# A change to a kernel

A Trainium2 kernel in raw Bass for eight cores. Each change is traced through the code before it is run; then its result is given, and at the end why.

## The inputs

From the reference program:

~~~python
D_MODEL = 1024
BATCH = 8
SEQ = 4096
DEPTH = 2
DEC_BATCH = 2
DEC_SEQ = 16384
MIX_WIDTH = D_MODEL
ATT_WIDTH = MIX_WIDTH // 2
MLSTM_WIDTH = MIX_WIDTH - ATT_WIDTH
ATT_HEADS = 4
ATT_VDIM = ATT_WIDTH // ATT_HEADS
ATT_QKDIM = ATT_VDIM // 2
MLSTM_HEADS = 4
MLSTM_DH = MLSTM_WIDTH // MLSTM_HEADS
N_GATES = 4 * MLSTM_HEADS
CONV_W = 5
FFN_HIDDEN = ((8 * D_MODEL + 3 * 256 - 1) // (3 * 256)) * 256
Q_BLOCK = 128
CHUNK = 128
EPS = 1e-6
ATT_QK_COLS = ATT_HEADS * 2 * ATT_QKDIM
IN_COLS = 2 * ATT_QK_COLS + ATT_WIDTH + 4 * MLSTM_WIDTH + N_GATES
SPLIT_POINTS = (
    ATT_QK_COLS,
    2 * ATT_QK_COLS,
    2 * ATT_QK_COLS + ATT_WIDTH,
    2 * ATT_QK_COLS + ATT_WIDTH + 2 * MLSTM_WIDTH,
    2 * ATT_QK_COLS + ATT_WIDTH + 3 * MLSTM_WIDTH,
    2 * ATT_QK_COLS + ATT_WIDTH + 4 * MLSTM_WIDTH,
)
def setup_inputs(seed: int = 0) -> dict:
    key = jax.random.key(seed)
    ks = jax.random.split(key, 16)
    f32 = jnp.float32
    def nrm(k, shape, s):
        return s * jax.random.normal(k, shape, f32)
    x_prompt = jax.random.normal(ks[0], (BATCH, SEQ, D_MODEL), f32)
    x_sample = jax.random.normal(ks[1], (DEC_BATCH, DEC_SEQ, D_MODEL), f32)
    norm1_w = 1.0 + nrm(ks[2], (DEPTH, D_MODEL), 0.01)
    w_in = nrm(ks[3], (DEPTH, D_MODEL, IN_COLS), D_MODEL ** -0.5)
    f_base = jnp.linspace(3.0, 6.0, MLSTM_HEADS, dtype=f32)
    b_gate = jnp.concatenate(
        [nrm(ks[4], (DEPTH, 2 * MLSTM_HEADS), 0.1),
         jnp.concatenate([f_base, f_base])[None, :] + nrm(ks[5], (DEPTH, 2 * MLSTM_HEADS), 0.1)],
        axis=-1)
    conv_w = nrm(ks[6], (DEPTH, CONV_W, 2 * MLSTM_WIDTH), CONV_W ** -0.5)
    conv_b = nrm(ks[7], (DEPTH, 2 * MLSTM_WIDTH), 0.01)
    lam = nrm(ks[8], (DEPTH, 4, ATT_QKDIM), 0.1)
    att_norm_w = 1.0 + nrm(ks[9], (DEPTH, ATT_VDIM), 0.01)
    mlstm_norm_w = 1.0 + nrm(ks[10], (DEPTH, MLSTM_HEADS, MLSTM_DH), 0.01)
    w_out = nrm(ks[11], (DEPTH, MIX_WIDTH, D_MODEL), MIX_WIDTH ** -0.5)
    norm2_w = 1.0 + nrm(ks[12], (DEPTH, D_MODEL), 0.01)
    w_ffn_in = nrm(ks[13], (DEPTH, D_MODEL, 2 * FFN_HIDDEN), D_MODEL ** -0.5)
    w_ffn_out = nrm(ks[14], (DEPTH, FFN_HIDDEN, D_MODEL), FFN_HIDDEN ** -0.5)
    final_norm_w = 1.0 + nrm(ks[15], (D_MODEL,), 0.01)
    return {"x_prompt": x_prompt, "x_sample": x_sample, "norm1_w": norm1_w, "w_in": w_in,
            "b_gate": b_gate, "conv_w": conv_w, "conv_b": conv_b, "lam": lam,
            "att_norm_w": att_norm_w, "mlstm_norm_w": mlstm_norm_w, "w_out": w_out,
            "norm2_w": norm2_w, "w_ffn_in": w_ffn_in, "w_ffn_out": w_ffn_out,
            "final_norm_w": final_norm_w}
~~~

## The kernel

This version passes the check below. Parts that the changes do not touch are left out, as marked.

~~~python
import math
from contextlib import ExitStack
import numpy as np
import ml_dtypes
import concourse.bass as bass
import concourse.mybir as mybir
from concourse.bass_utils import run_bass_kernel_spmd
F32 = mybir.dt.float32
BF16 = mybir.dt.bfloat16
AF = mybir.ActivationFunctionType
ALU = mybir.AluOpType
AX = mybir.AxisListType
D = 1024
FF = 2816
EPS = 1e-6
# ... lines 16 to 21 left out
class Prog:
# ... lines 23 to 34 left out
    def add(self, eng, fn, r=(), w=(), dma=False):
        deps = set(self.pending[eng])
        self.pending[eng] = set()
        for b in r:
            t = self.lastw.get(b)
            if t is not None:
                deps.add(t)
        for b in w:
            t = self.lastw.get(b)
            if t is not None:
                deps.add(t)
            for e2, i2 in self.rd_e.get(b, {}).items():
                deps.add(('e', e2, i2))
            for t2 in self.rd_d.get(b, ()):
                deps.add(t2)
        idx = len(self.ops[eng])
        if dma:
            n = self.ndma[eng]
            self.ndma[eng] += 1
            tok = ('d', eng, n)
            if n >= NSLOT:
                deps.add(('d', eng, n - NSLOT))
        else:
            tok = ('e', eng, idx)
        deps = {t for t in deps
                if not (t[0] == 'e' and t[1] == eng and not dma and (eng == 'pe' or not SAME_SYNC))}
        for b in r:
            if dma:
                self.rd_d.setdefault(b, []).append(tok)
            else:
                self.rd_e.setdefault(b, {})[eng] = idx
        for b in w:
            self.lastw[b] = tok
            self.rd_e[b] = {}
            self.rd_d[b] = []
        self.ops[eng].append([fn, deps, tok, False])
        return tok
# ... lines 72 to 86 left out
    def emit(self, block):
# ... lines 88 to 93 left out
        last = {e: 0 for e in self.engs}
# ... lines 95 to 106 left out
        def run(e, eo):
# ... lines 108 to 122 left out
            if e == 'sp':
                for q in ('sp', 'pool'):
                    n = self.ndma[q]
                    for k in range(max(0, n - NSLOT), n):
                        kk, s, v = semval(('d', q, k))
                        if waited.get(kk, 0) < v:
                            eo.wait_ge(s, v)
                            waited[kk] = v
                for q in self.engs:
                    if q != 'sp' and last[q] > 0:
                        eo.wait_ge(self.esem[q], last[q])
        @block.tensor
        def _(eo):
            run('pe', eo)
        @block.scalar
        def _(eo):
            run('act', eo)
        @block.vector
        def _(eo):
            run('dve', eo)
        @block.gpsimd
        def _(eo):
            run('pool', eo)
        @block.sync
        def _(eo):
            run('sp', eo)
def build(seq_lens, dbg=False, att_full=False, nlayers=2):
# ... lines 150 to 184 left out
    for si_, S_ in enumerate(seq_lens):
        o_ = _Scr()
        sfx = "_%d" % si_
        o_.qT = dscr("s_qT" + sfx, [4, 128, S_], BF16)
        o_.kT = dscr("s_kT" + sfx, [4, 128, S_], BF16)
        o_.Vx = dscr("s_Vx" + sfx, [S_, 4, 129], BF16)
        o_.MVx = dscr("s_MVx" + sfx, [S_, 4, 129], BF16)
        o_.MO = dscr("s_MO" + sfx, [S_, 512], F32)
        o_.CB = dscr("s_CB" + sfx, [S_ // 128, 128, 516], BF16)
        o_.mqT = dscr("s_mqT" + sfx, [512, S_], BF16)
        o_.mkT = dscr("s_mkT" + sfx, [512, S_], BF16)
        o_.mixT = dscr("s_mixT" + sfx, [1024, S_], BF16)
        o_.X1 = dscr("s_X1" + sfx, [S_, D], F32)
        SCS.append(o_)
    cur = [SCS[0]]
    with ExitStack() as st:
        P = Prog(nc, st)
        arena = st.enter_context(nc.sbuf_tensor("arena", [128, ACOLS], F32))
        psq = st.enter_context(nc.psum_tensor("psq", [128, 4, 512], F32))
        ps = [psq[:, i, :] for i in range(4)] + \
             [st.enter_context(nc.psum_tensor("ps%d" % i, [128, 512], F32))[:, :] for i in range(4, 8)]
        block = st.enter_context(nc.Block())
        def V(off, n, dt=F32, pat=None, **kw):
            ap = arena[:, off:off + n]
            if dt is BF16:
                ap = ap.bitcast(BF16)
            if pat:
                ap = ap.rearrange(pat, **kw)
            return ap
        def psb(i):
# ... lines 215 to 220 stand in the diff
            P.add('pe', lambda e: e.transpose(out, in_, ident), r, w)
        def act(out, in_, func, r=(), w=(), **kw):
            P.add('act', lambda e: e.activation(out=out, in_=in_, func=func, **kw), r, w)
        def cp(eng, out, in_, r=(), w=()):
            if eng == 'act':
                P.add('act', lambda e: e.copy(out=out, in_=in_), r, w)
            else:
                P.add(eng, lambda e: e.tensor_copy(out=out, in_=in_), r, w)
        def ts(eng, out, in0, s1, s2, op0, op1=None, r=(), w=()):
            if op1 is None:
                P.add(eng, lambda e: e.tensor_scalar(out=out, in0=in0, scalar1=s1, scalar2=None, op0=op0), r, w)
            else:
                P.add(eng, lambda e: e.tensor_scalar(out=out, in0=in0, scalar1=s1, scalar2=s2, op0=op0, op1=op1), r, w)
        def tt(eng, out, in0, in1, op, r=(), w=()):
            P.add(eng, lambda e: e.tensor_tensor(out=out, in0=in0, in1=in1, op=op), r, w)
        def stt(eng, out, in0, scalar, in1, op0, op1, r=(), w=()):
            P.add(eng, lambda e: e.scalar_tensor_tensor(out=out, in0=in0, scalar=scalar, in1=in1, op0=op0, op1=op1), r, w)
        def gather(out, src, i, w):
# ... lines 239 to 247 stand in the diff
        nw2 = V(o, 16); o += 16
        cwt = V(o, 80); o += 80
        cbt = V(o, 16); o += 16
        fnwb = V(o, 1024); o += 1024
        bgb = V(o, 32); o += 32
# ... lines 253 to 259 stand in the diff
        anwb = V(o, 256); o += 256
        mnwb = V(o, 1024); o += 1024
        assert o <= PH
# ... lines 263 to 271 left out
        ident_b = cbf[:, 0:128]
# ... lines 273 to 294 left out
        P.barrier()
# ... lines 296 to 304 left out
        P.barrier()
        def phase1(l, jobs):
# ... lines 307 to 311 left out
            xt = [V(b + i * 4096, 4096, F32, "p (s d) -> p s d", s=4) for i in range(2)]; b += 8192
            xn = [V(b + i * 512, 512, BF16) for i in range(2)]; b += 1024
            hT = [V(b + i * 2048, 2048, BF16, "p (c t) -> p c t", c=8) for i in range(2)]; b += 4096
            junk = V(b, 512, BF16); b += 512
            smv = V(b, 16); b += 16
# ... lines 317 to 329 left out
            for S, xin, scr, rot in jobs:
                for s_ in range(S // 512):
                    work.append((S, xin, scr, rot, s_))
# ... lines 333 to 339 stand in the diff
                cnt['ev'] += 1
                return 'dve' if cnt['ev'] % 3 == 0 else 'act'
            def loadx(w):
                S, xin, scr, rot, s_ = work[w]
                xb = w % 2
                if rot:
                    for sub in range(4):
                        gather(xt[xb][:, sub, :], xin, s_ * 4 + sub, ['xt%d' % xb])
                else:
                    dma('sp', xt[xb], xin[s_ * 512:(s_ + 1) * 512, :].rearrange("(s p) d -> p s d", p=128), w=['xt%d' % xb])
            def normA(w, nsub=4):
                xb = w % 2
                xk = 'xt%d' % xb
# ... lines 353 to 376 stand in the diff
                S, xin, scr, rot, s_ = work[w]
                n = S // 512
                nown = QS // 512 if rot else n
                p, q = w % 3, (w - 1) % 3
                lo = 0 if s_ <= nown else 4
                keys = [('pb', p, k) for k in range(lo, 8)]
                seam = rot and s_ * 512 % QS == 0
                mk = qmk[:, s_ * 512 // QS:s_ * 512 // QS + 1] if seam else 1.0
                if s_ > 0:
                    pk_ = [('pb', q, k) for k in range(lo, 8)]
                    ts('dve', PB[q][:, lo:8, 514:516], PB[p][:, lo:8, 2:4], mk, None, ALU.mult, r=keys, w=[('hr', q)])
# ... lines 388 to 400 left out
            def conv(w, blk):
                a = cnt['acc'] % 3
                cnt['acc'] += 1
                c0 = (l * 8 + blk) * 5
                p = w % 3
                rk = [('pb', p, blk), ('hl', p), ('hr', p)]
                ts('dve', acc[a], PB[p][:, blk, 0:512], cwt[:, c0:c0 + 1], None, ALU.mult, r=rk, w=[('acc', a)])
                for k in range(1, 5):
                    stt('dve', acc[a], PB[p][:, blk, k:k + 512], cwt[:, c0 + k:c0 + k + 1], acc[a], ALU.mult, ALU.add,
                        r=rk + [('acc', a)], w=[('acc', a)])
                silus.append((w, blk, a))
                if len(silus) > 1:
                    silu(*silus.pop(0))
            def silu(w, blk, a):
                S, xin, scr, rot, s_ = work[w]
                t0 = s_ * 512
                oi = cnt['ob'] % 3
# ... lines 418 to 437 left out
            def mains(w, cv):
                S, xin, scr, rot, s_ = work[w]
                xb = w % 2
                t0 = s_ * 512
                own = s_ < (QS // 512 if rot else S // 512)
                edge = rot and s_ == QS // 512
                hk = [('hT', xb, sub) for sub in range(4)]
                p = w % 3
                sq_ = 'pool' if w == 0 else 'sp'
                def wk(c0, n):
                    if w > 0:
# ... lines 449 to 458 stand in the diff
                    cp(evac_eng(), PB[p][:, blk, 2:2 + nt], ps[bk][:, 0:nt], r=[('ps', bk)], w=[('pb', p, blk)])
                halo(w)
                if w + 1 < NW:
                    normA(w + 1)
                for cb_ in range(0 if own else 4, 8):
                    bk = group(w, cb_ * 128, 128, wk, True, hk=hk)
                    fi = cnt['fo'] % 4
                    cnt['fo'] += 1
                    eng = evac_eng()
                    if cb_ < 4:
                        cp(eng, fo[fi], ps[bk][:, :], r=[('ps', bk)], w=[('fo', fi)])
                        dma(sq_, scr.qT[cb_, :, t0:t0 + 512], fo[fi], r=[('fo', fi)])
                    else:
                        if eng == 'act':
                            act(fo[fi], ps[bk][:, :], AF.Copy, r=[('ps', bk)], w=[('fo', fi)], scale=0.125)
                        else:
                            ts('dve', fo[fi], ps[bk][:, :], 0.125, None, ALU.mult, r=[('ps', bk)], w=[('fo', fi)])
# ... lines 476 to 486 stand in the diff
                        bk = group(w, col0, 512, wk, False, sub=sub, hk=hk)
                        src = ps[bk][:, :]
                        if which == 'av':
                            cp(evac_eng(), vt[i2][:, :, 0:128], src.rearrange("p (h e) -> p h e", h=4),
                               r=[('ps', bk), ('vt1', i2)], w=[('vt', i2)])
                            dma(sq_, scr.Vx[tk:tk + 128, :, :], vt[i2], r=[('vt', i2)])
                        elif which == 'mv':
                            cp(evac_eng(), mvt[i2][:, :, 0:128], src.rearrange("p (h e) -> p h e", h=4),
                               r=[('ps', bk), ('mvt1', i2)], w=[('mvt', i2)])
                            dma(sq_, scr.MVx[tk:tk + 128, :, :], mvt[i2], r=[('mvt', i2)])
                            conv_some(1)
                        else:
                            act(og[i2], src, AF.Tanh, r=[('ps', bk)], w=[('og', i2)], scale=0.5)
                            stt('dve', mot, og[i2], 1.0, mnwb[:, l * 512:(l + 1) * 512], ALU.add, ALU.mult,
                                r=[('og', i2)], w=['mot'])
                            dma(sq_, scr.MO[tk:tk + 128, :], mot, r=['mot'])
# ... lines 503 to 510 stand in the diff
                own = s_ < (QS // 512 if rot else S // 512)
                return [(w, blk) for blk in (range(8) if own else range(4, 8))]
            def prehalo(w):
                normA(w, 1)
                normX(w, 0)
                normT(w, 0, hTm, 'hTm')
# ... lines 517 to 525 left out
            def weights(c0, n):
                last_ = max(([6, 7, 8, 9, 10, 11, 0, 1, 2, 3, 4, 5, 12, 13, 14, 15].index(sl)
                             for sl in range(c0 // 225, (c0 + n - 1) // 225 + 1)))
                while wtodo and len(wdone) < last_ + 2:
# ... lines 530 to 532 left out
                    sk = 'stg%d' % i
                    dma('sp', stg[i], wv[:, :, sl * 225:(sl + 1) * 225], w=[sk])
                    for ch in range(8):
                        o_, i_ = Wb[:, ch, sl * 225:(sl + 1) * 225], stg[i][:, ch, :]
# ... lines 537 to 552 left out
            for i in range(2):
                P.add('dve', lambda e, a=vt[i][:, :, 128:129]: e.memset(a, 1.0), [], [('vt1', i)])
                P.add('dve', lambda e, a=mvt[i][:, :, 128:129]: e.memset(a, 1.0), [], [('mvt1', i)])
            for sub in range(4):
                normX(0, sub)
                normT(0, sub, *hdst(0, sub))
# ... lines 559 to 570 stand in the diff
        def key_tiles(h, qt, NKT, rot):
            if att_full:
                return list(range(NKT))
            dmin = 40.0 / SLOPES[h]
            if rot:
                lo = int(math.floor((qt * 512 - dmin) / 128.0))
                hi = int(math.floor((qt * 512 + 511 + dmin) / 128.0))
                return sorted({k % NKT for k in range(lo, hi + 1)})
            lo = max(0, int(math.floor((qt * 512 - dmin) / 128.0)))
            hi = min(NKT - 1, int(math.floor((qt * 512 + 511 + dmin) / 128.0)))
            return list(range(lo, hi + 1))
        def phase_att(l, jobs):
            SM = max(S for S, _, _ in jobs)
            b = PH
            NKM = SM // 128
            kTs = V(b, SM, BF16, "p (m t) -> p m t", m=2); b += SM
            Vs = V(b, (NKM * 129 + 1) // 2, BF16)[:, 0:NKM * 129].rearrange("p (k e) -> p k e", k=NKM); b += (NKM * 129 + 1) // 2
# ... lines 588 to 594 stand in the diff
            ot = [V(b + i * 256, 256, BF16) for i in range(2)]; b += 512
            sm = V(b, 32); b += 32
            gen = mlstm_gen(l, b, jobs)
            accreg = [(4 + (a // 3), (a % 3) * 129) for a in range(8)]
            KCH = min([2048] + [S for S, _, _ in jobs])
            tiles = [(j, h, qt) for j, (S, rot, _) in enumerate(jobs) for h in range(4)
                     for qt in range((QS if rot else S) // 512)]
            kt_of = [key_tiles(h, qt, jobs[j][0] // 128, jobs[j][1]) for j, h, qt in tiles]
            first_use, last_use = {}, {}
            for n, (j, h, qt) in enumerate(tiles):
# ... lines 605 to 608 left out
            def load_k(j, h, ch):
                c0 = ch * KCH
                S, rot, scr = jobs[j]
# ... lines 612 to 615 left out
            def load_v(j, h, ch):
                c0 = ch * KCH
                S, rot, scr = jobs[j]
# ... lines 619 to 625 left out
            def load_q(n):
                j, h, qt = tiles[n]
                S, rot, scr = jobs[j]
                t0 = qt * 512
# ... lines 630 to 641 left out
            def stageA(g):
                n, i, kt, _ = steps[g]
                j, h, qt = tiles[n]
# ... lines 645 to 670 left out
            def stageB(g):
                b0 = (g % 2) * 2
                act(pT2[g % 3], psq[:, b0:b0 + 2, :], AF.Exp, r=[('ps', b0), ('ps', b0 + 1)],
                    w=[('pT', g % 3, 0), ('pT', g % 3, 1)])
            def stageC(g):
                n, i, kt, cnt = steps[g]
                for m in range(2):
                    for sub in range(4):
                        bk, c0 = accreg[m * 4 + sub]
                        a_ = m * 4 + sub
# ... lines 681 to 720 stand in the diff
            load_q(0)
            for hc in loads_at.get(-1, []):
# ... lines 723 to 726 left out
            for g in range(NS):
                n, i, kt, cnt = steps[g]
                stageB(g)
                if g + 2 < NS:
                    stageA(g + 2)
                stageC(g)
# ... lines 733 to 749 stand in the diff
        def mlstm_gen(l, b, jobs, dry=False):
            if dry:
                for S, rot, scr in jobs:
                    NC = S // 128
                    NCO = QS // 128 if rot else NC
                    for _ in range(7 + 3 * (NC - 1) + 8 * NCO + 3 * (NC - NCO) + 2):
                        yield
                return
            NCM = max(S for S, _, _ in jobs) // 128
            def A(n, dt=F32, pat=None, **kw):
                nonlocal b
                v = V(b, n, dt, pat, **kw)
                b += n
                return v
            def A2(n, dt=F32, pat=None, **kw):
                return [A(n, dt, pat, **kw) for _ in range(2)]
            EXM = [[A(NCM * 4) for _ in range(4)] for _ in range(2)]
            qc = A2(256, BF16, "p (h t) -> p h t", h=4)
            kc = A2(256, BF16, "p (h t) -> p h t", h=4)
            vx = A2(258, BF16, "p (h e) -> p h e", h=4)
            mo = A2(512, F32, "p (h e) -> p h e", h=4)
            cbl = A2(258, BF16, "p (h e) -> p h e", h=4)
            vs1 = A2(258, BF16, "p (h e) -> p h e", h=4)
            smk = A2(256, BF16, "p (h j) -> p h j", h=4)
# ... lines 774 to 790 stand in the diff
            for S, rot, scr in jobs:
                NC = S // 128
                NCO = QS // 128 if rot else NC
                G = scr.Gs
                EX = [[EXM[d][k][:, 0:NC * 4].rearrange("p (c h) -> p c h", h=4) for k in range(4)] for d in range(2)]
                lf = [lfm[d][:, 0:NC * 4].rearrange("p (c h) -> p c h", h=4) for d in range(2)]
                for d in range(2):
                    fg = G[:, :, 8 + 4 * d:12 + 4 * d]
                    lk = 'm_mst'
                    stt('dve', lf[d], fg, -1.0, fg, ALU.mult, ALU.max, r=[], w=[lk])
                    act(lf[d], lf[d], AF.Exp, r=[lk], w=[lk], scale=-1.0)
# ... lines 802 to 804 left out
                for d in range(2):
                    ig = G[:, :, 4 * d:4 * d + 4]
                    lk = 'm_mst'
                    xk = [('m_ex', d, k) for k in range(4)]
# ... lines 809 to 818 left out
                    for k in range(4):
                        act(EX[d][k], EX[d][k], AF.Exp, r=[xk[k]], w=[xk[k]])
                for d in (1, 0):
# ... lines 822 to 825 left out
                    P.add('pool', lambda e, d=d: e.memset(Cst[d], 0.0), [], ck)
                    if d == 0 and not rot:
                        P.add('pool', lambda e: e.memset(Cb[0], 0.0), [], [('m_Cb', 0)])
                    x = [('m_ex', d, k) for k in range(4)]
# ... lines 830 to 846 stand in the diff
                            mm(pk[:, i * 129:(i + 1) * 129], kk[:, h, :], vx[bi][:, h, :], True, True,
                               r=['m_kk', ('m_vx', bi)], w=[B7])
                        for i in range(2):
                            h = half * 2 + i
                            stt('dve', Cst[d][:, h, :], Cst[d][:, h, :], EX[d][3][:, c, h:h + 1], pk[:, i * 129:(i + 1) * 129],
                                ALU.mult, ALU.add, r=[('m_C', d, h), x[3], B7], w=[('m_C', d, h)])
                    def tail1(c):
                        act(dd[:, 20:24], dd[:, 16:20], AF.Ln, r=['m_ss'], w=['m_ln'])
                        act(dd[:, 24:28], dd[:, 20:24], AF.Exp, r=['m_ln'], w=['m_rs'], scale=-0.5)
# ... lines 856 to 865 stand in the diff
                    load(0)
                    for ii, c in enumerate(order):
                        bi = ii % 2
# ... lines 869 to 871 left out
                        if rot and c % NCO == (0 if d == 0 else NCO - 1):
                            k_ = (c // NCO + d) % 4
                            ts('dve', Cst[d], Cst[d], qmk[:, k_:k_ + 1], None, ALU.mult, r=ck, w=ck)
                            if own and d == 0:
                                cp('pool', Cb[0], Cst[0], r=ck, w=[('m_Cb', 0)])
# ... lines 877 to 908 left out
                        for e_ in range(2):
                            cs, csk = (Cb[0], ('m_Cb', 0)) if e_ == 0 else (cbl[bi], ('m_cbl', bi))
                            for half in range(2):
# ... lines 912 to 925 left out
                                if e_ == 1 and half == 1:
                                    for f_ in range(2):
                                        stt('dve', dd[:, 4 * f_:4 * f_ + 4].unsqueeze(2), nd[f_][:, :, 128:129], -1.0,
                                            nd[f_][:, :, 128:129], ALU.mult, ALU.max,
                                            r=[('m_nd', f_, 0), ('m_nd', f_, 1)], w=[('m_dd', f_)])
                                    ts('dve', dd[:, 0:8], dd[:, 0:8], 1.0, None, ALU.max,
                                       r=[('m_dd', 0), ('m_dd', 1)], w=[('m_dd', 0), ('m_dd', 1)])
                                    P.add('dve', lambda e: e.reciprocal(out=dd[:, 8:16], in_=dd[:, 0:8]),
                                          [('m_dd', 0), ('m_dd', 1)], ['m_rd'])
                                    for f_ in range(2):
                                        tt('pool', hh[f_], nd[f_][:, :, 0:128], bc(dd[:, 8 + 4 * f_:12 + 4 * f_], 128), ALU.mult,
                                           r=[('m_nd', f_, 0), ('m_nd', f_, 1), 'm_rd'], w=[('m_hh', f_)])
                                yield
                        kstage(bi, c)
# ... lines 940 to 951 stand in the diff
                        if c == NCO - 1:
# ... lines 953 to 958 stand in the diff
            Wo = V(b, 4096, BF16, "p (c n) -> p c n", c=8); b += 4096
            W1 = V(b, 22528, BF16, "p (c n) -> p c n", c=8); b += 22528
            W2 = V(b, 11264, BF16, "p (c n) -> p c n", c=22); b += 11264
            sb0 = b
            xt, mx, hT = [], [], []
            for i in range(2):
                xt.append(V(b, 2048, F32, "p (s d) -> p s d", s=2)); b += 2048
                mx.append(V(b, 1024, BF16, "p (c t) -> p c t", c=8)); b += 1024
                hT.append(V(b, 1024, BF16, "p (c t) -> p c t", c=8)); b += 1024
            aT = V(b, 2816, BF16, "p (c t) -> p c t", c=22); b += 2816
            xn = [V(b + i * 512, 512, BF16) for i in range(2)]; b += 1024
            sg = [V(b + i * 256, 256) for i in range(3)]; b += 768
            smv = V(b, 16); b += 16
# ... lines 972 to 991 left out
            def weights(upto):
                while nit[0] < min(upto, len(items)):
                    src, dst, c0, n0, nch, wd, sc, key, sl = items[nit[0]]
                    i = nit[0] % 4
                    nit[0] += 1
                    sk = stgk[i]
                    st_ = stgv[i].rearrange("p (c n) -> p c n", c=nch)
                    dma('sp', st_, src, w=sk)
                    for q in range(1024 // 256):
                        ch, hf = q * 256 // wd, q * 256 % wd
                        o_ = dst[:, c0 + ch, n0 + hf:n0 + hf + 256]
                        i_ = st_[:, ch, hf:hf + 256]
                        eng = 'pool' if (nit[0] * 4 + q) % 3 == 0 else 'dve'
                        kk_ = (key, c0 + ch, (n0 + hf) // 256)
                        if sc is None:
                            cp(eng, o_, i_, r=sk, w=[kk_])
                        else:
                            ts(eng, o_, i_, sc[:, l * 8 + c0 + ch:l * 8 + c0 + ch + 1], None, ALU.mult, r=sk, w=[kk_])
            def wkey(key, ch, col0, n):
# ... lines 1011 to 1017 stand in the diff
            for S, xin, xout, final, scr_, rot in jobs:
                for it in range((QS if rot else S) // 256):
                    work.append((it, xin, xout, final, scr_, rot))
            def load(w):
                it, xin, xout, final, scr_, rot = work[w]
                p, t0 = w % 2, it * 256
                if rot:
                    for sub in range(2):
                        gather(xt[p][:, sub, :], xin, it * 2 + sub, [('xt', p, sub, 0), ('xt', p, sub, 1)])
# ... lines 1027 to 1030 left out
            def outproj(w):
                p = w % 2
                for sub in range(2):
                    for n in range(2):
# ... lines 1035 to 1037 left out
                               ch == 0, ch == 7, r=[('mx', p)] + (
                                   wkey('Wo', ch, n * 512, 512) if w == 0 else []), w=[('ps', bk)])
                        tt('dve', xt[p][:, sub, n * 512:(n + 1) * 512], xt[p][:, sub, n * 512:(n + 1) * 512], ps[bk][:, :],
# ... lines 1041 to 1052 stand in the diff
                    sumsq(p, sub, 4 * p + sub)
                rstd(4 * p, ('rs', p))
                for sub in range(2):
                    ts('dve', xn[sub], xt[p][:, sub, :], smv[:, 4 * p + sub:4 * p + sub + 1], None, ALU.mult,
# ... lines 1057 to 1069 stand in the diff
                bk = nbank()
                for half in range(2):
                    for ch in range(8):
                        mm(ps[bk][:, half * 256:half * 256 + 256], W1[:, ch, half * FF + j * 128:half * FF + (j + 1) * 128],
                           hT[p][:, ch, :], ch == 0, ch == 7, r=hk + (wkey(('W1', half * FF), ch, half * FF + j * 128, 128) if w == 0 else []),
                           w=[('ps', bk)])
                act(sg[j % 3], ps[bk][:, 0:256], AF.Silu, r=[('ps', bk)], w=[('sg', j % 3)])
                tt('dve', aT[:, j, :], sg[j % 3], ps[bk][:, 256:512], ALU.mult, r=[('sg', j % 3), ('ps', bk)],
                   w=[('aT', j)])
            def down(w, sub, n):
# ... lines 1080 to 1085 left out
                tt('dve', xt[p][:, sub, n * 512:(n + 1) * 512], xt[p][:, sub, n * 512:(n + 1) * 512], ps[bk][:, :],
                   ALU.add, r=[('ps', bk), ('xt', p, sub, n)], w=[('xt', p, sub, n)])
            def finish(w):
                it, xin, xout, final, scr_, rot = work[w]
                p, t0 = w % 2, it * 256
# ... lines 1091 to 1099 stand in the diff
                    for sub in range(2):
                        stt('dve', xt[p][:, sub, :], xt[p][:, sub, :], smv[:, 8 + sub:9 + sub], fnwb, ALU.mult, ALU.mult,
                            r=[('xt', p, sub, 0), ('xt', p, sub, 1), ('rsf', 0), ('ss', 8), ('ss', 9)],
                            w=[('xt', p, sub, 0), ('xt', p, sub, 1)])
                dma('pool', xout[t0:t0 + 256, :].rearrange("(s p) d -> p s d", p=128), xt[p],
                    r=[('xt', p, sub, n) for sub in range(2) for n in range(2)])
            NW = len(work)
# ... lines 1107 to 1110 left out
            trans(0)
            for w in range(NW):
                if 0 < w < NW - 1:
                    load(w + 1)
                for j in range(10):
                    if w == 0:
                        weights(8 + (j // 4 + 1) * 8 + 3)
                    up(w, j)
# ... lines 1119 to 1124 stand in the diff
                    up(w, j)
                if w == 0 and NW > 1:
                    load(1)
# ... lines 1128 to 1135 stand in the diff
                    trans(1)
                finish(w)
            P.barrier()
        for l in range(nlayers):
# ... lines 1140 to 1142 left out
            if l > 0:
                load_aux()
                P.barrier()
# ... lines 1146 to 1168 left out
    for s, sg in enumerate((1.0, -1.0)):
# ... lines 1170 to 1188 left out
    for s, sg in enumerate((1.0, -1.0)):
# ... lines 1190 to 1224 left out
def kernel(x_prompt, x_sample, norm1_w, w_in, b_gate, conv_w, conv_b, lam, att_norm_w, mlstm_norm_w,
# ... lines 1226 to 1228 left out
    B, S, _ = x_prompt.shape
    DB, DS, _ = x_sample.shape
    n = 8
    key = (S, DS)
    if key not in _CACHE:
# ... lines 1234 to 1252 left out
~~~

## The check

Each version is built for the chip and then run in the instruction-level simulator with its race detector on. The run must end, and the outputs must be finite and agree with the reference within bounds. A version can fail by a data race, a semaphore race, a deadlock, NaN or inf, wrong values, a read of memory that it has not written, or a refusal by the build. The simulator fills memory that was never written with NaN and refuses most reads of bytes that still belong to an earlier tile.

## Change 1, to the kernel above

~~~diff
--- before.py
+++ after.py
@@ -215,6 +215,8 @@
             return ps[i][:, :].bitcast(BF16)
         def dma(q, out, in_, r=(), w=()):
             P.add(q, lambda e: e.dma_start(out=out, in_=in_), r, w, dma=True)
+        def dmaT(out, in_, r=(), w=()):
+            P.add('sp', lambda e: e.dma_start_transpose(out=out, in_=in_), r, w, dma=True)
         def mm(out, lhsT, rhs, start, stop, r=(), w=()):
             P.add('pe', lambda e: e.matmul(out, lhsT=lhsT, rhs=rhs, start=start, stop=stop), r, w)
         def tr(out, in_, ident, r=(), w=()):
@@ -239,9 +241,10 @@
             P.add('pool', lambda e: e.indirect_dma_start(
                 out=out, out_offset=None, in_=src,
                 in_offset=bass.IndirectOffsetOnAxis(ap=gidx[:, i:i + 1], axis=0)), [], w, dma=True)
-        def rsqrt_chain(v, n, key):
-            act(v, v, AF.Sqrt, r=[key], w=[key])
-            P.add('dve', lambda e: e.reciprocal(out=v, in_=v), [key], [key])
+        def rsqrt(v, keys):
+            ts('dve', v, v, EPS, None, ALU.add, r=keys, w=keys)
+            act(v, v, AF.Sqrt, r=keys, w=keys)
+            P.add('dve', lambda e: e.reciprocal(out=v, in_=v), keys, keys)
         o = 0
         cbf = V(o, 320, BF16); o += 320
         nw1 = V(o, 16); o += 16
@@ -253,7 +256,7 @@
         nlam = V(o, 8); o += 8
         zer = V(o, 8, BF16); o += 8
         gidx = V(o, seq_lens[1] // 128).bitcast(mybir.dt.int32); o += seq_lens[1] // 128
-        qmk = V(o, 4); o += 4
+        qmk = V(o, 4); o += 8
         PH3 = o
         cf = V(o, 1536); o += 1536
         lamb = V(o, 512); o += 512
@@ -333,7 +336,7 @@
             NW = len(work)
             cnt = {'bank': 0, 'ev': 0, 'fo': 0, 'ob': 0, 'acc': 0}
             def nbank():
-                k = 2 + cnt['bank'] % 6
+                k = cnt['bank'] % 8
                 cnt['bank'] += 1
                 return k
             def evac_eng():
@@ -353,24 +356,16 @@
                 c0 = xb * 4
                 for sub in range(nsub):
                     c = c0 + sub
-                    act(junk, xt[xb][:, sub, :], AF.Square, r=[xk], w=['junk', ('ss', c)], accum_out=smv[:, c:c + 1])
-                sk = [('ss', c0 + i) for i in range(nsub)]
-                v = smv[:, c0:c0 + nsub]
-                ts('dve', v, v, 1.0 / D, EPS, ALU.mult, ALU.add, r=sk, w=sk)
-                act(v, v, AF.Sqrt, r=sk, w=sk)
-                P.add('dve', lambda e: e.reciprocal(out=v, in_=v), sk, sk)
+                    act(junk, xt[xb][:, sub, :], AF.Square, r=[xk], w=['junk', ('ss', c)], scale=1.0 / 32,
+                        accum_out=smv[:, c:c + 1])
+                rsqrt(smv[:, c0:c0 + nsub], [('ss', c0 + i) for i in range(nsub)])
             def normX(w, sub):
                 c = w % 2 * 4 + sub
                 nb = sub % 2
                 act(xn[nb], xt[w % 2][:, sub, :], AF.Copy, r=['xt%d' % (w % 2), ('ss', c)], w=[('xn', nb)],
                     scale=smv[:, c:c + 1])
             def normT(w, sub, dst, dk):
-                nb = sub % 2
-                pb = psb(nb)
-                for ch in range(8):
-                    tr(pb[:, ch * 128:(ch + 1) * 128], xn[nb][:, ch * 128:(ch + 1) * 128], ident_b,
-                       r=[('xn', nb)], w=[('ps', nb)])
-                cp('dve', dst, pb.rearrange("p (c t) -> p c t", c=8), r=[('ps', nb)], w=[dk])
+                dmaT(dst, xn[sub % 2], r=[('xn', sub % 2)], w=[dk])
             def hdst(w, sub):
                 return hT[w % 2][:, :, sub * 128:(sub + 1) * 128], ('hT', w % 2, sub)
             def halo(w):
@@ -449,10 +444,15 @@
                         return []
                     weights(c0, n)
                     return [('Wb', sl, ch) for sl in range(c0 // 225, (c0 + n - 1) // 225 + 1) for ch in range(8)]
+                last = w + 1 == NW
                 def conv_some(n):
-                    for _ in range(n):
+                    for _ in range(2 * n if last else n):
                         if cv:
                             conv(*cv.pop(0))
+                def ahead(sub):
+                    if not last:
+                        normX(w + 1, sub)
+                        normT(w + 1, sub, *hdst(w + 1, sub))
                 for blk in (range(8) if own or edge else range(4, 8)):
                     nt = 2 if blk < 4 and not own else 512
                     bk = group(w, 1536 + blk * 128, 128, wk, True, nt=nt, hk=hk)
@@ -476,11 +476,13 @@
                         dma(sq_, scr.kT[cb_ - 4, :, t0:t0 + 512], fo[fi], r=[('fo', fi)])
                     if cb_ % 2 == 1:
                         conv_some(1)
+                    if cb_ in (5, 7):
+                        ahead(cb_ // 2 - 2)
                 for sub in range(4):
                     tk = t0 + sub * 128
                     i2 = sub % 2
-                    if w + 1 < NW:
-                        normX(w + 1, sub)
+                    if sub < 2:
+                        ahead(sub + 2)
                     for which, col0 in (('av', 1024), ('mv', 2560), ('mo', 3072)):
                         if which == 'mo' and not own:
                             continue
@@ -503,8 +505,8 @@
                     bk = group(w, 3584, 16, wk, False, sub=sub, hk=hk)
                     tt('dve', scr.Gs[:, s_ * 4 + sub, :], ps[bk][:, 0:16], bgb[:, l * 16:(l + 1) * 16], ALU.add,
                        r=[('ps', bk)], w=[('Gs', w, sub)])
-                    if w + 1 < NW:
-                        normT(w + 1, sub, *hdst(w + 1, sub))
+                    if last:
+                        conv_some(1)
                 conv_some(len(cv))
             def convs(w):
                 S, xin, scr, rot, s_ = work[w]
@@ -559,12 +561,10 @@
             fetch(1)
             for w in range(NW):
                 fetch(w + 2)
-                mains(w, convs(w - 1) if w > 0 else [])
+                mains(w, (convs(w - 1) if w > 0 else []) + (convs(w) if w + 1 == NW else []))
                 if w + 2 < NW and work[w + 2][3] and work[w + 2][4] == 0:
                     prehalo(w + 2)
                     loadx(w + 2)
-            for c_ in convs(NW - 1):
-                conv(*c_)
             while silus:
                 silu(*silus.pop(0))
             P.barrier()
@@ -588,7 +588,7 @@
             qx = [V(b + i * 1024, 1024, BF16, "p (s m t) -> p s m t", s=2, m=2) for i in range(2)]; b += 2048
             pT2 = [V(b + i * 512, 512, BF16, "p (m t) -> p m t", m=2) for i in range(3)]
             pT = [[pT2[i][:, m, :] for m in range(2)] for i in range(3)]; b += 1536
-            ov = [V(b, 1032, F32, "p (a e) -> p a e", a=8)] * 2; b += 1032
+            ov = V(b, 1032, F32, "p (a e) -> p a e", a=8); b += 1032
             av = V(b, 512, F32, "p (a e) -> p a e", a=4); b += 512
             av2 = V(b, 512, F32, "p (a e) -> p a e", a=4); b += 512
             obf = [V(b + i * 256, 256, BF16, "p (a e) -> p a e", a=4) for i in range(2)]; b += 512
@@ -681,40 +681,38 @@
                         mm(ps[bk][:, c0:c0 + 129], pT[g % 3][m][:, sub * 128:(sub + 1) * 128], Vs[:, kt, :],
                            i == 0 and a_ % 3 == 0, i == cnt - 1 and (a_ % 3 == 2 or a_ == 7),
                            r=[('pT', g % 3, m), ('Vs', kt * 128 // KCH)], w=[('acc', bk)])
-            def epi1(n):
-                o_ = ov[n % 2]
+            ovk = [('ov', 0, 4), ('ov', 0, 5), ('ov', 0, 6)]
+            def epiA(n):
                 for bk in range(4, 7):
                     na = 3 if bk < 6 else 2
-                    cp('dve', o_[:, (bk - 4) * 3:(bk - 4) * 3 + na, :],
+                    cp('dve', ov[:, (bk - 4) * 3:(bk - 4) * 3 + na, :],
                        ps[bk][:, 0:na * 129].rearrange("p (a e) -> p a e", a=na),
                        r=[('acc', bk)], w=[('ov', 0, bk)])
-                ovk = [('ov', 0, 4), ('ov', 0, 5), ('ov', 0, 6)]
-                P.add('dve', lambda e: e.reciprocal(out=sm[:, 0:8].unsqueeze(2), in_=o_[:, :, 128:129]), ovk, ['rinv'])
+            def epiB(n):
+                P.add('dve', lambda e: e.reciprocal(out=sm[:, 0:8].unsqueeze(2), in_=ov[:, :, 128:129]), ovk, ['rinv'])
                 ts('dve', sm[:, 8:12], sm[:, 4:8], nlam[:, l:l + 1], None, ALU.mult, r=['rinv'], w=['rl'])
-                tt('dve', av, o_[:, 0:4, 0:128], sm[:, 0:4].unsqueeze(2).to_broadcast([128, 4, 128]), ALU.mult,
+                tt('dve', av, ov[:, 0:4, 0:128], sm[:, 0:4].unsqueeze(2).to_broadcast([128, 4, 128]), ALU.mult,
                    r=ovk + ['rinv'], w=['av'])
-                tt('dve', av2, o_[:, 4:8, 0:128], sm[:, 8:12].unsqueeze(2).to_broadcast([128, 4, 128]), ALU.mult,
+            def epiC(n):
+                tt('dve', av2, ov[:, 4:8, 0:128], sm[:, 8:12].unsqueeze(2).to_broadcast([128, 4, 128]), ALU.mult,
                    r=ovk + ['rl'], w=['av2'])
                 tt('dve', av, av, av2, ALU.add, r=['av', 'av2'], w=['av'])
                 tt('pool', av2, av, av, ALU.mult, r=['av'], w=['av2'])
+            def epiD(n):
                 P.add('dve', lambda e: e.tensor_reduce(out=sm[:, 16:20], in_=av2, axis=AX.X, op=ALU.add), ['av2'], ['ssq'])
                 ts('dve', sm[:, 16:20], sm[:, 16:20], 1.0 / 128, EPS, ALU.mult, ALU.add, r=['ssq'], w=['ssq'])
-            def epi2(n):
+            def epiL(n):
                 act(sm[:, 20:24], sm[:, 16:20], AF.Ln, r=['ssq'], w=['lnq'])
                 act(sm[:, 24:28], sm[:, 20:24], AF.Exp, r=['lnq'], w=['rsq'], scale=-0.5)
-                for sub in range(4):
-                    stt('dve', obf[n % 2][:, sub, :], av[:, sub, :], sm[:, 24 + sub:25 + sub],
-                        anwb[:, l * 128:(l + 1) * 128], ALU.mult, ALU.mult, r=['av', 'rsq'], w=[('obf', n % 2)])
-            def epi3(n):
+            def epiE(n, sub):
+                stt('dve', obf[n % 2][:, sub, :], av[:, sub, :], sm[:, 24 + sub:25 + sub],
+                    anwb[:, l * 128:(l + 1) * 128], ALU.mult, ALU.mult, r=['av', 'rsq'], w=[('obf', n % 2)])
+            def epiF(n):
+                dmaT(ot[n % 2].rearrange("p (a q) -> p a q", a=4), obf[n % 2].rearrange("p a e -> p (a e)"),
+                     r=[('obf', n % 2)], w=[('ot', n % 2)])
+            def epiG(n):
                 j, h, qt = tiles[n]
-                t0 = qt * 512
-                oi = n % 2
-                pb = psb(7)
-                for sub in range(4):
-                    tr(pb[:, sub * 128:(sub + 1) * 128], obf[oi][:, sub, :], ident_b,
-                       r=[('obf', oi)], w=[('ps', 7)])
-                cp('dve', ot[oi], pb[:, 0:512], r=[('ps', 7)], w=[('ot', oi)])
-                dma('pool', jobs[j][2].mixT[h * 128:(h + 1) * 128, t0:t0 + 512], ot[oi], r=[('ot', oi)])
+                dma('pool', jobs[j][2].mixT[h * 128:(h + 1) * 128, qt * 512:(qt + 1) * 512], ot[n % 2], r=[('ot', n % 2)])
             pend = []
             todo = sum(1 for _ in mlstm_gen(l, b, jobs, True))
             done = 0
@@ -733,17 +731,18 @@
                 while done < todo * (g + 1) // NS:
                     next(gen)
                     done += 1
-                pend = [(t - 1, f, a) for t, f, a in pend]
-                while pend and pend[0][0] <= 0:
-                    _, f, a = pend.pop(0)
-                    f(a)
+                for t, f, a in pend:
+                    if t == g:
+                        f(*a)
+                pend = [x for x in pend if x[0] > g]
                 if i == cnt - 1:
                     for hc in loads_at.get(n, []):
                         load_v(*hc)
-                    epi1(n)
-                    pend += [(6, epi2, n), (8, epi3, n)]
-            for _, f, a in pend:
-                f(a)
+                    epiA(n)
+                    pend += [(g + 1, epiB, (n,)), (g + 2, epiC, (n,)), (g + 4, epiD, (n,)), (g + 5, epiL, (n,))]
+                    pend += [(g + 6, epiE, (n, sub)) for sub in range(4)] + [(g + 8, epiF, (n,)), (g + 11, epiG, (n,))]
+            for t, f, a in pend:
+                f(*a)
             for _ in gen:
                 pass
             P.barrier()
@@ -774,17 +773,18 @@
             kk = A(256, BF16, "p (h d) -> p h d", h=4)
             nd = [A(516, F32, "p (h e) -> p h e", h=4) for _ in range(2)]
             hh = [A(512, F32, "p (h e) -> p h e", h=4) for _ in range(2)]
-            sq = A(512, F32, "p (h e) -> p h e", h=4)
+            b = (b + 7) // 8 * 8
+            kn = A2(256, BF16, "p (h d) -> p h d", h=4)
             dd = A(32)
             Cst = [A(516, F32, "p (h e) -> p h e", h=4) for _ in range(2)]
             Cb = A2(258, BF16, "p (h e) -> p h e", h=4)
             memb = A(256, BF16, "p (h e) -> p h e", h=4)
+            b = (b + 7) // 8 * 8
             mstf = A(1024)
             mst = mstf.bitcast(BF16).rearrange("p (h t) -> p h t", h=4)
             lfm = [mstf[:, d * 512:d * 512 + NCM * 4] for d in range(2)]
             assert b <= GTOP, (b, GTOP)
             pk = ps[7]
-            pkb = psb(7)
             B7 = ('ps', 7)
             def bc(ap, n):
                 return ap.unsqueeze(2).to_broadcast([128, ap.shape[1], n])
@@ -830,17 +830,15 @@
                     def load(ii, d=d, order=order):
                         c = order[ii]
                         t0, bi, own = c * 128, ii % 2, order[ii] < NCO
-                        dma('sp', kc[bi], scr.mkT[:, t0:t0 + 128].rearrange("(h d) t -> d h t", h=4), w=[('m_kc', bi)])
+                        dmaT(kn[bi].rearrange("p (o h) d -> p o (h d)", o=1), scr.mkT[:, t0:t0 + 128], w=[('m_kn', bi)])
                         dma('sp', vx[bi], scr.MVx[t0:t0 + 128, :, :], w=[('m_vx', bi)])
                         if d == 0 and own:
+                            dma('sp', kc[bi], scr.mkT[:, t0:t0 + 128].rearrange("(h d) t -> d h t", h=4), w=[('m_kc', bi)])
                             dma('sp', qc[bi], scr.mqT[:, t0:t0 + 128].rearrange("(h d) t -> d h t", h=4), w=[('m_qc', bi)])
                             dma('sp', cbl[bi], scr.CB[c].rearrange("p (h e) -> p h e", h=4),
                                 r=[('m_CBd', c)], w=[('m_cbl', bi)])
                     def kstage(bi, c, d=d, x=x):
-                        for h in range(4):
-                            tr(pkb[:, h * 128:(h + 1) * 128], kc[bi][:, h, :], ident_b, r=[('m_kc', bi)], w=[B7])
-                        tt('dve', kk, pkb[:, 0:512].rearrange("p (h d) -> p h d", h=4), bc(EX[d][2][:, c, :], 128), ALU.mult,
-                           r=[B7, x[2]], w=['m_kk'])
+                        tt('dve', kk, kn[bi], bc(EX[d][2][:, c, :], 128), ALU.mult, r=[('m_kn', bi), x[2]], w=['m_kk'])
                     def cstage(bi, c, half, d=d, x=x):
                         for i in range(2):
                             h = half * 2 + i
@@ -856,10 +854,9 @@
                         tt('dve', hh[0], hh[0], bc(dd[:, 24:28], 128), ALU.mult, r=[('m_hh', 0), 'm_rs'], w=[('m_hh', 0)])
                         tt('dve', memb, hh[0], mo[c % 2], ALU.mult, r=[('m_hh', 0), ('m_mo', c % 2)], w=['m_memb'])
                     def tail2(c):
-                        for h in range(4):
-                            tr(pkb[:, h * 128:(h + 1) * 128], memb[:, h, :], ident_b, r=['m_memb'], w=[B7])
-                        cp('dve', mst[:, :, (c % 4) * 128:(c % 4 + 1) * 128],
-                           pkb[:, 0:512].rearrange("p (h t) -> p h t", h=4), r=[B7], w=['m_mst'])
+                        dmaT(mst[:, :, (c % 4) * 128:(c % 4 + 1) * 128], memb.rearrange("p h e -> p (h e)"),
+                             r=['m_memb'], w=['m_mst'])
+                    def tail3(c):
                         if c % 4 == 3:
                             dma('pool', scr.mixT[512:1024, (c // 4) * 512:(c // 4 + 1) * 512].rearrange("(h e) t -> e h t", h=4),
                                 mst, r=['m_mst'])
@@ -940,12 +937,14 @@
                         yield
                         cstage(bi, c, 0)
                         tt('dve', hh[0], hh[0], hh[1], ALU.add, r=[('m_hh', 0), ('m_hh', 1)], w=[('m_hh', 0)])
-                        tt('pool', sq, hh[0], hh[0], ALU.mult, r=[('m_hh', 0)], w=['m_sq'])
+                        tt('pool', hh[1], hh[0], hh[0], ALU.mult, r=[('m_hh', 0)], w=[('m_hh', 1)])
+                        if c > 0:
+                            tail3(c - 1)
                         yield
                         cstage(bi, c, 1)
                         cp('pool', Cb[0], Cst[0], r=ck, w=[('m_Cb', 0)])
-                        P.add('dve', lambda e: e.tensor_reduce(out=dd[:, 16:20], in_=sq, axis=AX.X, op=ALU.add),
-                              ['m_sq'], ['m_ss'])
+                        P.add('dve', lambda e: e.tensor_reduce(out=dd[:, 16:20], in_=hh[1], axis=AX.X, op=ALU.add),
+                              [('m_hh', 1)], ['m_ss'])
                         ts('dve', dd[:, 16:20], dd[:, 16:20], 1.0 / 128, EPS, ALU.mult, ALU.add, r=['m_ss'], w=['m_ss'])
                         dma('sp', mo[bi], scr.MO[c * 128:(c + 1) * 128, :].rearrange("p (h e) -> p h e", h=4), w=[('m_mo', bi)])
                         yield
@@ -953,6 +952,7 @@
                             tail1(c)
                             yield
                             tail2(c)
+                            tail3(c)
                             yield
         def phase3(l, jobs):
             b = PH3
@@ -1011,7 +1011,7 @@
                 return [(key, ch, c) for c in range(col0 // 256, (col0 + n - 1) // 256 + 1)]
             bank = [0]
             def nbank():
-                k = 1 + bank[0] % 7
+                k = bank[0] % 8
                 bank[0] += 1
                 return k
             work = []
@@ -1041,12 +1041,9 @@
                            ALU.add, r=[('ps', bk), ('xt', p, sub, n)], w=[('xt', p, sub, n)])
             def sumsq(p, sub, c):
                 act(xn[sub], xt[p][:, sub, :], AF.Square, r=[('xt', p, sub, 0), ('xt', p, sub, 1)],
-                    w=[('xn', sub), ('ss', c)], accum_out=smv[:, c:c + 1])
+                    w=[('xn', sub), ('ss', c)], scale=1.0 / 32, accum_out=smv[:, c:c + 1])
             def rstd(c, key):
-                ts('dve', smv[:, c:c + 2], smv[:, c:c + 2], 1.0 / D, EPS, ALU.mult, ALU.add,
-                   r=[('ss', c), ('ss', c + 1)], w=[key])
-                act(smv[:, c:c + 2], smv[:, c:c + 2], AF.Sqrt, r=[key], w=[key])
-                P.add('dve', lambda e: e.reciprocal(out=smv[:, c:c + 2], in_=smv[:, c:c + 2]), [key], [key])
+                rsqrt(smv[:, c:c + 2], [('ss', c), ('ss', c + 1), key])
             def norm(w):
                 p = w % 2
                 for sub in range(2):
@@ -1057,13 +1054,8 @@
                        r=[('xt', p, sub, 0), ('xt', p, sub, 1), ('rs', p), ('ss', 4 * p + sub)], w=[('xn', sub)])
             def trans(w):
                 p = w % 2
-                pb = psb(0)
                 for sub in range(2):
-                    for ch in range(8):
-                        tr(pb[:, ch * 128:(ch + 1) * 128], xn[sub][:, ch * 128:(ch + 1) * 128], ident_b,
-                           r=[('xn', sub)], w=[('ps', 0)])
-                    cp('dve', hT[p][:, :, sub * 128:(sub + 1) * 128], pb.rearrange("p (c t) -> p c t", c=8),
-                       r=[('ps', 0)], w=[('hT', p, sub)])
+                    dmaT(hT[p][:, :, sub * 128:(sub + 1) * 128], xn[sub], r=[('xn', sub)], w=[('hT', p, sub)])
             def up(w, j):
                 p = w % 2
                 hk = [('hT', p, 0), ('hT', p, 1)]
@@ -1091,9 +1083,9 @@
                 if final:
                     for sub in range(2):
                         act(sg[sub].bitcast(BF16), xt[p][:, sub, 0:512], AF.Square, r=[('xt', p, sub, 0)],
-                            w=[('sg', sub), ('ss', 8 + sub)], accum_out=smv[:, 8 + sub:9 + sub])
+                            w=[('sg', sub), ('ss', 8 + sub)], scale=1.0 / 32, accum_out=smv[:, 8 + sub:9 + sub])
                         act(sg[sub].bitcast(BF16), xt[p][:, sub, 512:1024], AF.Square, r=[('xt', p, sub, 1)],
-                            w=[('sg', sub), ('ss', 10 + sub)], accum_out=smv[:, 10 + sub:11 + sub])
+                            w=[('sg', sub), ('ss', 10 + sub)], scale=1.0 / 32, accum_out=smv[:, 10 + sub:11 + sub])
                     tt('dve', smv[:, 8:10], smv[:, 8:10], smv[:, 10:12], ALU.add,
                        r=[('ss', 8), ('ss', 9), ('ss', 10), ('ss', 11)], w=[('ss', 8), ('ss', 9)])
                     rstd(8, ('rsf', 0))
@@ -1119,6 +1111,7 @@
                 if 0 < w < NW - 1:
                     outproj(w + 1)
                     norm(w + 1)
+                    trans(w + 1)
                 for j in range(10, 22):
                     if w == 0:
                         weights(8 + (j // 4 + 1) * 8 + 3 if j < 20 else len(items))
@@ -1128,8 +1121,6 @@
                 for sub in range(2):
                     for n in range(2):
                         down(w, sub, n)
-                        if sub == 0 and n == 1 and 0 < w < NW - 1:
-                            trans(w + 1)
                 if w == 0 and NW > 1:
                     outproj(1)
                     norm(1)
~~~

### Trace

1. The diff in order.
   - `dmaT` adds a transposing DMA on `sp`. `rsqrt` replaces `rsqrt_chain`. `qmk` advances `o` by 8.
   - Phase 1: `nbank` gives banks 0..7. `normA` squares with scale 1/32. `normT` becomes a DMA from `xn` to `hT` or `hTm`. `ahead` moves `normX`/`normT`. The last window also takes its own convs.
   - Attention: one `ov`. The epilogue splits into A, B, C, D, L, E, F, G with absolute due steps. `ot` is filled by `dmaT`.
   - mLSTM: `sq` is replaced by `hh[1]`. `kn` is loaded by a transposing DMA. `kc` is loaded only for own chunks with d == 0. `mst` is filled by `dmaT`, and `tail3` stores it. `pkb` is gone.
   - Phase 3: `nbank` gives 0..7, scale 1/32, `rstd` uses `rsqrt`, `trans` uses `dmaT` and moves earlier.

2. Is each transpose legal? All operands are bf16, and every destination is in SBUF. Partition counts are 128. Every `dmaT` is issued from `sp`, which is HWDGE, as the Trainium skill's DMA page requires. That page also says two transposing streams corrupt each other. The pool queue carries `gather` without transpose and plain stores, so there is one stream only.

3. Are destinations 32-byte aligned, that is, at a multiple of 8 F32 columns?
   - Before `PH3`: 320+16+16+80+16+1024+32+8+8+128+8 = 1656 = 8·207. With `o += 4` it would be 1652, which is misaligned. In phase 3 `hT` follows 4096, 22528, 11264, 2048 and 1024, all multiples of 8.
   - `ot` sits at PH plus 16384+8256+2048+1536+1032+512+512+512 = 30792 = 8·3849.
   - `kn` and `mstf` follow `b = (b + 7) // 8 * 8`. Slices of `hT` and `mst` step by 128 bf16, or 256 bytes.
   - The value of `PH` and the offset of `hTm` are in lines left out. The printed `assert o <= PH` now needs 1656+1536+512+256+1024 = 4984, formerly 4980.

4. Do the layouts agree with the removed transposes?
   - `hT[:, c, t]` should be `xn[t, c*128+p]`. The output is [128, 8, 128] and the input [128, 1024], and blocked transposition gives that.
   - `ot[e, a, q] = obf[q, a*128+e]`, stored to `mixT[h*128+e, qt*512+a*128+q]`: right.
   - `kn`: input `mkT[:, t0:t0+128]` is [512, 128], output [128, 1, 512], so `kn[t, h, d] = mkT[h*128+d, t]`. The old `pkb` held the same. `mst` takes [128, 4, 128] from [128, 512]: right. The builder's code for this call is not printed.

5. The normalisation: Σ(x/32)² = Σx²/1024, which is the old mean. Then EPS is added, followed by square root and reciprocal. In `finish` both halves carry 1/32, their sum is the mean, and `rstd(8)` adds EPS once. The values agree.

6. Phase 1 order, w = 0. `normA(1)` follows `halo(0)`. `cb_` 5 gives `ahead(0)` and 7 gives `ahead(1)`. `sub` 0 and 1 give `ahead(2)` and `ahead(3)`. All four slices of `hT[1]` are written before `mains(1)`. A non-own window runs `cb_` from 4 to 7 and still meets 5 and 7. Does `ahead(2)` overwrite `xn[0]` while the DMA of sub 0 reads it? The DMA is recorded in `rd_d[('xn', 0)]`, and `for t2 in self.rd_d.get(b, ())` makes ACT wait for it. PE readers of `hT` carry `hk`, whose last writer is a `('d', ...)` token, so PE waits for landed data.

7. The last window. `cv` holds convs(NW-2), then convs(NW-1). The first `conv_some` call stands after `halo(w)`, which follows every `PB` evacuation. Do the last tile's right halos exist? The old code called `convs(NW - 1)` directly after `mains`, so whatever sets `('hr', p)` lies in `mains` or before it. `halo` is the printed place that writes these halos, and its remaining lines are left out. The tail call `conv_some(len(cv))` loops at least as often as needed, guarded by `if cv`. At most one pending silu remains between convs over three `acc` slots.

8. Banks 0..7 in phase 1 and phase 3. The fixed `psb(0)`/`psb(1)` uses in `normT` and `trans` vanish. Eight groups rotate under key `('ps', k)`, and a reader's token is waited for by the bank's next writer. Attention uses `('acc', bk)` for banks 4..6, with `P.barrier()` between phases. Two matmul halves of `up` share a bank one after the other, the first complete before the second clears bits.

9. The attention epilogue. Could B(n+1) overwrite `av` before E(n) reads it? With `epiA(n)` at g, E is due at g+6, and B(n+1) is due at g+cnt+1. For `qt` 0 without rotation, `lo = 0` and `hi` is at least floor(511/128) = 3, and any dmin of 1 or more makes it 4 or more. So cnt is at least 5 and B(n+1) comes at g+6 or later. At equality the list order puts E(n), appended earlier, first. Middle tiles also reach before their start, so they are longer.
   - `ov` is rewritten at g+5 or later, after C at g+2. `sm[:, 16:20]` is rewritten by D(n+1) at g+9 or later, after L at g+5.
   - `obf[n % 2]` is rewritten by E(n+2) at g+16 or later, F at g+8 has been issued, and `rd_d` closes its completion. `ot` likewise: F(n+2) comes at g+18 or later, after G at g+11.
   - After the loop, leftovers run in list order, tile n-1 before n, and F before G.

10. `hh[1]` as square buffer. The DVE add reads `hh[1]` under `('m_hh', 1)`, then the pool writes it, and that write waits for `rd_e` of DVE. The reduce reads under the same key. The next chunk's pool product into `hh[1]` waits for the reduce.

11. `mst`. Four `dmaT` calls write disjoint slices under one key. Each has `lastw['m_mst']`, the previous DMA, as a dependency, because the filter drops only `'e'` tokens. So the pool store in `tail3`, waiting for the last one, has all four. `tail3(c - 1)` runs in iteration c, before `tail2(c)` is reached. The call of `tail2(c - 1)` is in lines left out, among those ahead of this point in the iteration, since none appears after it. For c = NCO-1 `tail2` and `tail3` follow directly. The next job's `lf` write waits through `rd_d`. The number of yields is unchanged, so `next(gen)` matches the dry count.

12. `kc` missing for d == 1 or non-own chunks: `kstage` now reads `kn`, loaded unconditionally under `('m_kn', bi)`. The remaining readers of `kc` stand in left-out lines; `qc` and `cbl` already had the same own condition. `m_kk` is then read by `cstage` on PE, and DVE's next write waits for that.

13. Phase 3. `trans(w + 1)` directly after `norm(w + 1)` writes `hT` of the other parity, while `up(w, j)` reads `hT[w % 2]`. Its old readers were `up(w-1)`, tracked. `xn` rewrites wait for the DMA reads. `rsqrt` writes `('ss', c)`, `('ss', c+1)` and `key`, which the scale in `norm` reads.

14. Can `sp` block for ever, with loads behind a waiting transpose? `P.add` only names tokens of earlier calls, and each engine emits in call order, so no cycle can form. The slot dependency `n - NSLOT` is earlier too.

15. Space in the mLSTM part: `sq` gave 512 columns and `kn` takes 512, with at most 14 columns of padding. `ov` is unchanged. The limit `GTOP` is not printed.

16. No fault emerges. The riskiest new access is `epiB` rewriting `av` under a due-step schedule, closed by cnt of at least 5 and by `for t, f, a in pend` running in list order. The transposes' alignment is closed by `qmk ... o += 8` and the rounding of `b`. The remaining doubt is in unseen constants and the transposing call's own checks. The forecast is a pass.

Verdict before the run: it passes the check (chance of passing: 82 in 100).

### Result

The version passed the check. It also gave the right result on a Trainium2 chip.

## Why change 1 passed

A near version was refused by the build:

~~~text
AssertionError: DMA transpose output arena starts 16 bytes past a 32-byte boundary of its SBUF partition; it must start on one, or hardware writes part of the output 32 bytes too far, past its end.
  line 146, in emit: @block.sync
  line 148, in _: run('sp', eo)
  line 118, in run: ins = fn(eo)
  line 219, in <lambda>: P.add('sp', lambda e: e.dma_start_transpose(out=out, in_=in_), r, w, dma=True)
~~~

From that version to this one (the hunks that bear on the fault; 6 others are left out):

~~~diff
--- before.py
+++ after.py
@@ -255,5 +257,5 @@
         zer = V(o, 8, BF16); o += 8
         gidx = V(o, seq_lens[1] // 128).bitcast(mybir.dt.int32); o += seq_lens[1] // 128
-        qmk = V(o, 4); o += 4
+        qmk = V(o, 4); o += 8
         PH3 = o
         cf = V(o, 1536); o += 1536
@@ -771,4 +774,5 @@
             nd = [A(516, F32, "p (h e) -> p h e", h=4) for _ in range(2)]
             hh = [A(512, F32, "p (h e) -> p h e", h=4) for _ in range(2)]
+            b = (b + 7) // 8 * 8
             kn = A2(256, BF16, "p (h d) -> p h d", h=4)
             dd = A(32)
@@ -776,4 +780,5 @@
             Cb = A2(258, BF16, "p (h e) -> p h e", h=4)
             memb = A(256, BF16, "p (h e) -> p h e", h=4)
+            b = (b + 7) // 8 * 8
             mstf = A(1024)
             mst = mstf.bitcast(BF16).rearrange("p (h t) -> p h t", h=4)
~~~

The place most easily broken is the start of each `dma_start_transpose` output. The rule is the Trainium skill's DMA constraint (SBUF alignment: 32 bytes), which the message confirms. In `V`, one F32 column is 4 bytes, so a start must be a multiple of 8 columns.

With 128 columns for `gidx`, `qmk = V(o, 4); o += 4` puts `PH3` at 1652 columns, 6608 bytes. That is 16 past a boundary, and phase 3's `hT` inherits it. `o += 8` gives 1656.

In `mlstm_gen`, the allocations before `kn` add 4096+512+512+516+1024+516+516+512+256+1032+1024 = 10516 columns, 4 over a multiple of 8. The entry offset, `PH`+31336, is aligned if `PH` is, so unrounded `kn` also starts 16 bytes off. The first `b = (b + 7) // 8 * 8` cures it. From `kn` to `mstf` is 512+32+1032+516+256 = 2348 columns, again 4 over, so the second rounding keeps `mst` aligned. Without either rounding, `mst` would have been aligned by luck: 12864 = 8·1608.

The message's 16 bytes fit both `kn` and phase 3's `hT` and name neither. `kn` is likely the first met, since attention precedes phase 3 on `sp`.

The trace in hindsight. The forecast was right. Step 3 decided it: it found 1656 against 1652 columns and cited the rounding before `kn` and `mstf`. It did not total the mLSTM columns, so it did not show that unrounded `kn` would be off. 

Several steps rested on unprinted facts: the value of `PH` and the place of `hTm` (3), the builder's transpose call (4), the rest of `halo` (7), `SLOPES` for "cnt at least 5" (9), and where `tail2(c - 1)` is called (11). Step 16 named `epiB` on `av` as riskiest, while the near version broke on alignment. The result settles that the build accepts the transposes and that outputs agree, in the simulator and on a chip. It gives no value for those unseen items.

To carry over. When a change turns PE transposes into DMA transposes, total the columns before each SBUF destination and check that it starts on a 32-byte boundary; recheck later destinations after each rounding, since a pad can misalign one that was aligned before.
